# A change to a kernel

A Trainium2 kernel in raw Bass. Each change is traced through the code before it is run; then its result is given, and at the end why.

## The inputs

From the reference program:

~~~python
D_MODEL = 1024
BATCH = 1
SEQ = 1024
DEPTH = 2
RET_HEADS = 4
RET_DK = 128
RET_DV = 256
RET_CHUNK = 128
RET_THETA = 10000.0
DIL_HEADS = 8
DIL_HD = 64
DIL_PAIRS = ((128, 1), (512, 4), (2048, 16))
DIL_BLOCK = 128
ROPE_THETA = 500000.0
ROPE_DIMS = DIL_HD // 4
GDN_HEADS = 8
GDN_DK = 128
GDN_DV = 128
GDN_CHUNK = 64
GDN_CONV = 4
D_FF = 2816
FFN_CONV = 3
DN_ALPHA = (2.0 * DEPTH) ** 0.25
DN_BETA = (8.0 * DEPTH) ** -0.25
EPS = 1e-5
N_EVEN = (DEPTH + 1) // 2
N_ODD = DEPTH // 2
RET_QK_W = RET_HEADS * RET_DK
RET_V_W = RET_HEADS * RET_DV
DIL_W = DIL_HEADS * DIL_HD
EV_IN = 2 * RET_QK_W + 2 * RET_V_W + 3 * DIL_W
EV_MIX = RET_V_W + DIL_W
GDN_W = GDN_HEADS * GDN_DK
OD_IN = 4 * GDN_W + 2 * GDN_HEADS
kernel_name = "hybrid_retention_dilated_gdn_deepnorm"
F32 = jnp.float32
_drawn_inputs = setup_inputs
def setup_inputs(seed: int = 0) -> dict:
    key = jax.random.key(seed)
    ks = jax.random.split(key, 20)
    nrm = lambda kk, shape, scale: jax.random.normal(kk, shape, F32) * scale
    x = nrm(ks[0], (BATCH, SEQ, D_MODEL), 1.0)
    start = jax.random.randint(ks[1], (BATCH, 1), 0, 4096, dtype=jnp.int32)
    positions = start + jnp.arange(SEQ, dtype=jnp.int32)[None, :]
    ev_w_in = nrm(ks[2], (N_EVEN, D_MODEL, EV_IN), D_MODEL ** -0.5)
    ev_w_out = nrm(ks[3], (N_EVEN, EV_MIX, D_MODEL), EV_MIX ** -0.5 * DN_BETA)
    od_w_in = nrm(ks[4], (N_ODD, D_MODEL, OD_IN), D_MODEL ** -0.5)
    od_conv_w = nrm(ks[5], (N_ODD, GDN_CONV, 3 * GDN_W), GDN_CONV ** -0.5)
    od_a_log = jnp.log(jax.random.uniform(ks[6], (N_ODD, GDN_HEADS), F32, 1.0, 16.0))
    dt = jnp.exp(jax.random.uniform(ks[7], (N_ODD, GDN_HEADS), F32, math.log(1e-3), math.log(1e-1)))
    od_dt_bias = dt + jnp.log(-jnp.expm1(-dt))
    od_norm_w = 1.0 + nrm(ks[8], (N_ODD, GDN_DV), 0.02)
    od_w_out = nrm(ks[9], (N_ODD, GDN_W, D_MODEL), GDN_W ** -0.5 * DN_BETA)
    ffn_w_up = nrm(ks[10], (DEPTH, D_MODEL, 2 * D_FF), D_MODEL ** -0.5)
    ffn_conv_w = nrm(ks[11], (DEPTH, FFN_CONV, 2 * D_FF), FFN_CONV ** -0.5)
    ffn_conv_b = nrm(ks[12], (DEPTH, 2 * D_FF), 0.01)
    ffn_w_down = nrm(ks[13], (DEPTH, D_FF, D_MODEL), D_FF ** -0.5 * DN_BETA)
    ln1_g = 1.0 + nrm(ks[14], (DEPTH, D_MODEL), 0.02)
    ln1_b = nrm(ks[15], (DEPTH, D_MODEL), 0.01)
    ln2_g = 1.0 + nrm(ks[16], (DEPTH, D_MODEL), 0.02)
    ln2_b = nrm(ks[17], (DEPTH, D_MODEL), 0.01)
    return {"x": x, "positions": positions, "ev_w_in": ev_w_in, "ev_w_out": ev_w_out,
            "od_w_in": od_w_in, "od_conv_w": od_conv_w, "od_a_log": od_a_log,
            "od_dt_bias": od_dt_bias, "od_norm_w": od_norm_w, "od_w_out": od_w_out,
            "ffn_w_up": ffn_w_up, "ffn_conv_w": ffn_conv_w, "ffn_conv_b": ffn_conv_b,
            "ffn_w_down": ffn_w_down, "ln1_g": ln1_g, "ln1_b": ln1_b,
            "ln2_g": ln2_g, "ln2_b": ln2_b}
def setup_inputs(seed=0):
    import zlib
    import numpy as np
    out = dict(_drawn_inputs(seed))
    spreads = {}
    factors = {'od_norm_w': 24.525, 'ffn_conv_b': 8.0, 'ln1_b': 3.571, 'ln2_b': 3.768}
    for name, (base, spread) in spreads.items():
        noise = np.random.default_rng([zlib.crc32(name.encode()), seed]).standard_normal(out[name].shape)
        drawn = base * np.exp(spread * noise) if base else spread * noise
        out[name] = __import__('jax').numpy.asarray(drawn.astype(out[name].dtype))
    for name, factor in factors.items():
        out[name] = (out[name] * factor).astype(out[name].dtype)
    return out
~~~

## The kernel

This version passes the check below. Parts that the changes do not touch are left out, as marked.

~~~python
from contextlib import ExitStack
import numpy as np
import concourse.bass as bass
import concourse.mybir as mybir
from concourse.alu_op_type import AluOpType as ALU
P = 128
SEQ = 1024
D = 1024
TT = SEQ // P
KD = D // P
NB = 512
HALF_T = TT // 2
HALF = SEQ // 2
RET_HEADS, RET_DK, RET_DV = 4, 128, 256
# ... lines 15 to 22 left out
D_FF = 2816
KF = D_FF // P
# ... lines 25 to 34 left out
class Scope:
    def __init__(self, nc, ctx, prefix):
        self.nc, self.ctx, self.prefix, self.sems = nc, ctx, prefix, []
        ctx.callback(self.clear)
    def sbuf(self, name, shape, dt=F32, side=None):
        return self.ctx.enter_context(self.nc.sbuf_tensor(f"{self.prefix}_{name}", shape, dt, side=side))
    def psum(self, name, shape, dt=F32):
        return self.ctx.enter_context(self.nc.psum_tensor(f"{self.prefix}_{name}", shape, dt))
    def sem(self, name):
        self.sems.append(self.nc.alloc_semaphore(name=f"{self.prefix}_{name}"))
        return self.sems[-1]
# ... lines 46 to 49 left out
def f32(ap):
    return ap.bitcast(F32)
# ... lines 52 to 54 left out
class Beside:
    def __init__(self, **steps):
        self.steps = steps
# ... lines 58 to 60 left out
class Ahead:
    def __init__(self, sc, name, place, cuts, sources, n_in):
        self.place, self.sources = place, sources
        self.w_in = [sc.sem(f"{name}_w_in{s}") for s in range(n_in)]
        self.hi_ready = sc.sem(f"{name}_hi_ready")
        self.lo_ready = sc.sem(f"{name}_lo_ready")
        width = 2 * D // cuts
        self.cuts = [slice(i * width, (i + 1) * width) for i in range(cuts)]
    def load(self, sp):
        width = 2 * D // len(self.sources)
        for i, source in enumerate(self.sources):
            sp.dma_start(self.place[2][:, i * width:(i + 1) * width], source).then_inc(self.w_in[i], 16)
    def split_hi(self, act):
        hi, lo, raw = self.place
        for sem in self.w_in[:len(self.sources)]:
            act.wait_ge(sem, 16)
        for cut in self.cuts:
            act.copy(hi[:, cut], raw[:, cut]).then_inc(self.hi_ready, 1)
    def split_lo(self, dve):
        hi, lo, raw = self.place
        for i, cut in enumerate(self.cuts):
            dve.wait_ge(self.hi_ready, i + 1)
            dve.tensor_tensor(lo[:, cut], raw[:, cut], f32(hi[:, cut]), ALU.subtract).then_inc(self.lo_ready, 1)
class AheadRows:
    def __init__(self, top, name, raw, hi, lo, dram, weights):
        self.raw, self.hi, self.lo, self.dram, self.weights = raw, hi, lo, dram, weights
        self.a_in = [top.sem(f"{name}_a_in{s}") for s in range(2)]
    def load(self, sp):
        for s in range(2):
            sp.dma_start(self.raw[:, s], self.dram[s, :, 0:HALF]).then_inc(self.a_in[s], 16)
    def split_hi(self, act):
        for s in range(2):
            act.wait_ge(self.a_in[s], 16)
            act.copy(self.hi[:, s], self.raw[:, s]).then_inc(self.weights.hi_ready, 1)
    def split_lo(self, dve):
        for s in range(2):
            dve.wait_ge(self.weights.hi_ready, s + 3)
# ... lines 98 to 125 stand in the diff
            act.copy(self.hi[:, 2 * s:2 * s + 2], self.raw[:, 2 * s:2 * s + 2]).then_inc(self.a_hi_done, 1)
    def split_lo(self, dve):
        for s in range(2):
            cut = slice(2 * s, 2 * s + 2)
            dve.wait_ge(self.a_hi_done, s + 1)
            dve.tensor_tensor(self.lo[:, cut], self.raw[:, cut], f32(self.hi[:, cut]), ALU.subtract).then_inc(self.a_lo_done, 1)
class Late:
    FIRST = 6
    def __init__(self, y, gain_b, bias_b, stats, mean_var, rstd, power, ident, out, hi, raw, total, half=False):
        self.total, self.blocks = total, (1,) if half else (0, 1)
        self.y, self.gain_b, self.bias_b, self.stats, self.mean_var = y, gain_b, bias_b, stats, mean_var
        self.rstd, self.power, self.ident, self.out, self.hi, self.raw = rstd, power, ident, out, hi, raw
        self.last = TT - 1
# ... lines 139 to 145 left out
    def place(self, t):
        return self.places[(t - self.FIRST) % 2]
    def normalize(self, dve):
# ... lines 149 to 155 left out
        dve.wait_ge(self.stats_done, len(self.blocks))
# ... lines 157 to 176 left out
    def copy(self, act):
        for t in range(self.FIRST, TT):
            tok = slice(t * P, (t + 1) * P)
            turned = self.place(t).rearrange("p (k t) -> p k t", t=P)
            act.wait_ge(self.turned, t - self.FIRST + 1)
            act.copy(self.hi[:, :, tok], turned).then_inc(self.hi_copied, 1)
            act.copy(self.raw[:, :, tok], turned).then_inc(self.raw_copied, 1)
# ... lines 184 to 194 left out
class FirstChunk:
    def __init__(self, nc, top, spare, below):
        W = RET_HEADS * RET_DK
# ... lines 198 to 211 left out
    def place(self, sc):
        sc.sbuf("first", [P, 10 * SEQ])
# ... lines 214 to 243 left out
class DeltaFirst:
    def __init__(self, nc, top):
# ... lines 246 to 256 left out
    def place(self, sc):
        H = GDN_HEADS
        sc.sbuf("first_chunk", [P, 10 * H * P + (LEVELS + 1) * BLK])
# ... lines 260 to 270 left out
def project_tokens(nc, name, xhi, xlo, w, n_tiles, out, x_dram=None, beside=None, func=ACT.Copy,
                   stored=None, first=None, places=None):
    with ExitStack() as ctx:
        sc = Scope(nc, ctx, name)
# ... lines 275 to 283 left out
        w_in = first.w_in if first else [sc.sem(f"w_in{s}") for s in range(2)]
# ... lines 285 to 291 left out
        KH = KD // 2
        if x_dram is not None:
            x_raw = sc.sbuf("x_raw", [P, KD, SEQ])
# ... lines 295 to 334 left out
            def split_hi(n, with_x=False, done=0):
                for k in range(done, KD):
                    if k % KH == 0:
                        act.wait_ge(w_in[k // KH], 16 * n + 16)
                    act.wait_ge(w_used, KD * n + k + 1)
                    act.copy(at(w_hi, k), w_raw[:, k]).then_inc(hi_ready, 1)
                    if with_x:
                        split_x(0, k)
# ... lines 343 to 375 left out
            def split_lo(n, with_x=False, done=0):
                for k in range(done, KD):
                    dve.wait_ge(hi_ready, KD * n + k + 1)
                    dve.tensor_tensor(at(w_lo, k), w_raw[:, k], f32(at(w_hi, k)), ALU.subtract).then_inc(lo_ready, 1)
                    if with_x:
                        split_x(0, k)
# ... lines 382 to 426 left out
def project_pairs(nc, name, xhi, xlo, w, n_tiles, out, x_dram, beside, stored, chunk, factor, cos, sin, ident):
    KH = KD // 2
    ORDER = 7
    GROUPS = (n_tiles - 1) // 2
    PLAIN = KD
    with ExitStack() as ctx:
        sc = Scope(nc, ctx, name)
# ... lines 434 to 442 left out
        w_in = [sc.sem(f"w_in{b}") for b in range(4)]
# ... lines 444 to 450 left out
        prod_done = sc.sem("prod_done")
# ... lines 452 to 456 left out
        toks = [slice(0, HALF), slice(HALF, SEQ)]
# ... lines 458 to 653 left out
        def _(dve):
# ... lines 655 to 670 left out
            def split_lo(g, i):
                p = ORDER * g + i
                for k in range(KH):
                    dve.wait_ge(hi_ready, PLAIN + KH * p + k + 1)
                    dve.tensor_tensor(w_lo[:, p % 2, k], source(i)[:, k], f32(w_hi[:, p % 2, k]), ALU.subtract
                                      ).then_inc(lo_ready, 1)
# ... lines 677 to 688 left out
            def add(g, i):
                p = ORDER * g + i
                for t in range(HALF_T):
                    if i == 1:
                        kept, made, side = stage, ORDER * g + 1, 1
                        dve.wait_ge(copied, 4 * HALF_T * g + t + 1)
                    elif i == 4:
                        kept, made, side = stage, ORDER * g + 3, 3
                        dve.wait_ge(copied, 4 * HALF_T * g + 2 * HALF_T + t + 1)
                    else:
                        kept, made, side = u2, ORDER * g + 5, 5
# ... lines 700 to 747 left out
def ffn_up(nc, kept, xhi, xlo, x_raw, w_raw, w, taps_dram, h_dram, h_stored, first, places, following, rows, ident, late=None):
    KH = KD // 2
    PLAIN = 2
    ORDER = 7
    LAST = KF - 1
    with ExitStack() as ctx:
# ... lines 754 to 763 stand in the diff
        taps_in = sc.sem("taps_in")
        first_in, first_hi, first_lo = first.w_in[0], first.hi_ready, first.lo_ready
# ... lines 766 to 774 left out
        prod_done = sc.sem("prod_done")
        u1_done, u2_done, u3_done, u4_done = (sc.sem(f"u{n}_done") for n in range(1, 5))
        c11_done, c12_done, c21_done, c22_done = (kept.sem(f"c{e}_done") for e in (11, 12, 21, 22))
        tap_done = kept.sem("tap_done")
        tap_added = kept.sem("tap_added")
        gate_done = kept.sem("gate_done")
        up_done = kept.sem("up_done")
        h_done = kept.sem("h_done")
        SUMMED = (2, 1, 3)
        W = KF - PLAIN
        toks = [slice(0, HALF), slice(HALF, SEQ)]
# ... lines 786 to 833 left out
        def gate_up(dve, j):
            dve.wait_ge(gate_done, 2 * j + 2)
            dve.wait_ge(up_done, j + 1)
            if j >= PLAIN:
                dve.wait_ge(h_stored[j % 2], 16 * (j // 2))
# ... lines 839 to 843 left out
        def _(sp):
# ... lines 845 to 853 left out
            for m in range(W):
                store_h(sp, m)
                if m + 2 < W:
                    sp.wait_ge(lo_done, ORDER * (m + 1))
                    load_raw(m + 4)
            sp.wait_ge(lo_done, ORDER * W)
# ... lines 860 to 868 stand in the diff
            def whole(j, cuts):
                pe.wait_ge(first_lo, j + 1)
                done = {(g, f): 0 for g in range(2) for f in range(2)}
                for n, (g, f, ks) in enumerate(cuts):
                    for k in ks:
                        for ww, xx in ((whole_hi, xhi), (whole_hi, xlo), (whole_lo, xhi)):
                            mm = pe.matmul(acc[:, j, g, toks[f]], ww[j][:, g, k], xx[:, k, toks[f]],
# ... lines 876 to 940 left out
        def _(act):
# ... lines 942 to 998 left out
            for m in range(W):
# ... lines 1000 to 1007 left out
                if more:
                    split_hi(m + 1, 4)
# ... lines 1010 to 1016 stand in the diff
                    last_tap(act, m + PLAIN, 1)
        @block.vector
        def _(dve):
# ... lines 1020 to 1033 left out
            def first_difference_lo(k):
                dve.wait_ge(t_hi_done, 3 * KH + k + 1)
                dve.tensor_tensor(xlo[:, k, toks[1]], piece(0, k), f32(xhi[:, k, toks[1]]), ALU.subtract).then_inc(t_lo_done, 1)
# ... lines 1037 to 1050 left out
            def split_lo(m, i):
                dve.wait_ge(hi_done, ORDER * m + i + 1)
                if i == 5:
                    dve.wait_ge(sums_done, 4 * m + 4)
                dve.tensor_tensor(slot(1, i), source(m, i), f32(slot(0, i)), ALU.subtract).then_inc(lo_done, 1)
# ... lines 1056 to 1167 left out
def project_out(nc, name, a, k_tiles, w, resid, gain, bias, ident, out, hi=None, place=None,
                first=None, following=None, rows=None, a_stored=None, lead=None, raw=None, spread=False, more=None):
    with ExitStack() as ctx:
        sc = Scope(nc, ctx, name)
        w_raw = sc.sbuf("w_raw", [P, 2, D])
        w_hi, w_lo = (part.rearrange("p (s n) -> p s n", s=2) for part in place[:2])
        if rows:
            a_raw, a_hi, a_lo, a_in = rows.raw, rows.hi, rows.lo, rows.a_in
# ... lines 1176 to 1198 left out
        w_in = first.w_in if first else [sc.sem(f"w_in{s}") for s in range(2)]
# ... lines 1200 to 1222 left out
        EARLY = Late.FIRST if more else TT
        OWN = TT - 1 if more else TT
# ... lines 1225 to 1263 left out
            def load(step, k, s, hf):
                sp.wait_ge(lo_ready, 2 * step + 2)
                sp.dma_start(w_raw[:, s], w[ds(k, 1)].rearrange("a p n -> (a p) n")).then_inc(w_in[s], 16)
                if rows:
                    load_a(k, s, hf)
# ... lines 1269 to 1432 left out
        def _(dve):
            dve.sem_inc(lo_ready, 4)
            dve.memset(power[:], -0.5).then_inc(power_set, 1)
            def split_lo(hf, k, s):
                step = hf * k_tiles + k
                dve.wait_ge(hi_ready, 2 * step + 1)
                dve.tensor_tensor(a_lo[:, s], a_part(k, s, hf), f32(a_hi[:, s]), ALU.subtract).then_inc(lo_ready, 1)
                dve.wait_ge(hi_ready, 2 * step + 2)
                dve.tensor_tensor(w_lo[:, s], w_raw[:, s], f32(w_hi[:, s]), ALU.subtract).then_inc(lo_ready, 1)
# ... lines 1442 to 1469 left out
            def finish(t):
                dve.wait_ge(centred, in_turn(t))
                dve.wait_ge(rstd_done, t + 1)
                dve.scalar_tensor_tensor(out=y[:, t], in0=y[:, t], scalar=rstd[:, t], in1=bias_b[:],
                                         op0=ALU.mult, op1=ALU.add).then_inc(finished[0], 1)
# ... lines 1475 to 1540 left out
def project_blocks(nc, name, w, resid, gain, bias, out, one, first, rows, a_stored, lead, lent, space=None, turning=None):
    KH = KF // 2
    BLOCKS = (KH + 1) // 2
    ORDER = 7
    CHUNKS = ORDER * BLOCKS
    ENDING = 3
    PAIRS = 2 * BLOCKS
    P1, P7, P6, P4, P5, P2, P3 = range(ORDER)
    with ExitStack() as ctx:
        sc = Scope(nc, ctx, name)
        with ExitStack() as shared:
            w_kept = Scope(nc, shared, name).sbuf("w_kept", [P, KH, HALF])
# ... lines 1553 to 1555 left out
        sc.sbuf("rest", [P, HALF])
        y = sc.sbuf("y", [P, TT, D])
        stats = sc.sbuf("stats", [P, TT, 2, 6])
# ... lines 1559 to 1577 stand in the diff
        a_hi_done, a_lo_done, w_hi_done, w_lo_done = rows.a_hi_done, rows.a_lo_done, first.w_hi_done, first.w_lo_done
        a_sum, w_sum = sc.sem("a_sum"), sc.sem("w_sum")
# ... lines 1580 to 1583 left out
        rstd_ready, rstd_done = sc.sem("rstd_ready"), sc.sem("rstd_done")
        centred, finished = sc.sem("centred"), sc.sem("finished")
        turned, raw_copied = sc.sem("turned"), sc.sem("raw_copied")
        stored = sc.sem("stored")
        dram = rows.dram
        LEFT, RIGHT = slice(0, NB), slice(NB, 2 * NB)
        FIRST_TOKS, LAST_TOKS = slice(0, HALF), slice(HALF, SEQ)
        def block(c):
            i, s = divmod(c, BLOCKS)
            return (s - 1) % BLOCKS if i == P3 else s
        def size(j):
            return min(2, KH - 2 * j)
        def kept(x, j):
            return x[:, 2 * j:2 * j + size(j)]
        def place(q):
            if q < PAIRS:
                return (6, 8, 0, 2, 4, 6)[q // 2] + q % 2
            return (q - PAIRS) % 6
        def last_in(q):
            return [e for e in range(q) if place(e) == place(q)]
        def ring(q, j):
            e = place(q)
            return (w_lent[:, e] if e < TT else y[:, 2 * e - 12:2 * e - 10, RIGHT])[:, 0:size(j)]
        def ring_of(c):
            i, s = divmod(c, BLOCKS)
            return 2 * s + 1 if i == P7 else BLOCKS * (2 + (P4, P5, P2, P3).index(i)) + s
        def slot(c):
            s = c % 4
            if s < 2:
                cut = slice(2 * s, 2 * s + 2)
                return rows.hi[:, cut], rows.lo[:, cut], first.hi[:, cut], first.lo[:, cut]
            if s == 3:
                return ending if c == CHUNKS - ENDING else own
            hi, lo = (part.rearrange("p (x k n) -> p x k n", x=2, n=HALF) for part in one[:2])
            return hi[:, 0], lo[:, 0], hi[:, 1], lo[:, 1]
        def a_source(c):
            i, j = c // BLOCKS, block(c)
            return kept(a_raw if i in (P4, P5, P2) else a_kept, j)
        def w_source(c):
            i, j = c // BLOCKS, block(c)
            return kept(w_kept, j) if i in (P1, P6) else ring(ring_of(c), j)
        def tile(n, t):
            half, cols = ((1, LEFT), (0, RIGHT), (0, LEFT), (0, LEFT), (0, RIGHT), (1, LEFT), (1, RIGHT))[n]
            return y[:, HALF_T * half + t, cols]
        def bank(i, t):
            return acc[:, 1 if i in (P1, P6, P5, P3) else 0, t]
        def turn_place(t):
            return acc[:, 0, t % 2 * 2:t % 2 * 2 + 2].rearrange("p b n -> p (b n)").rearrange("p (k t) -> p k t", t=P)
        if turning:
            ident, hi, raw, following = turning
        def wait_ring(eng, q):
            eng.wait_ge(w_in[place(q)], 16 * (len(last_in(q)) + 1))
        code = ctx.enter_context(nc.Block())
        @code.sync
        def _(sp):
            def load_a_kept(j):
                sp.dma_start(kept(a_kept, j), dram[:, 2 * j:2 * j + size(j), LAST_TOKS]).then_inc(a_kept_in[j], 16)
            def load_w_kept(j):
                sp.dma_start(kept(w_kept, j), w[:, 2 * j:2 * j + size(j), LEFT]).then_inc(w_kept_in[j], 16)
            def load_a(use, j):
                if use == 1:
                    sp.wait_ge(a_sum, j + 1)
                if use > 1:
                    sp.wait_ge(a_lo_done, BLOCKS * (P4 if use == 2 else P5) + j + 1)
                k = 2 * j + (0, KH, 0, KH)[use]
                toks = (FIRST_TOKS, FIRST_TOKS, LAST_TOKS, LAST_TOKS)[use]
                sp.dma_start(kept(a_raw, j), dram[:, k:k + size(j), toks]).then_inc(a_in[j], 16)
            def load_ring(q):
                if last_in(q):
                    before = last_in(q)[-1]
                    if before < PAIRS:
                        sp.wait_ge(w_sum, before + 1)
                        if before % 2:
                            sp.wait_ge(w_lo_done, BLOCKS * P7 + before // 2 + 1)
                    else:
                        sp.wait_ge(w_lo_done, BLOCKS * P4 + before - PAIRS + 1)
                if q < 2 * BLOCKS:
                    j, down, cols = q // 2, (KH, 0)[q % 2], RIGHT
                else:
                    n, s = divmod(q - 2 * BLOCKS, BLOCKS)
                    j = block(BLOCKS * (P4, P5, P2, P3)[n] + s)
                    down, cols = KH, (LEFT, RIGHT, LEFT, RIGHT)[n]
                k = 2 * j + down
# ... lines 1667 to 1681 stand in the diff
                load_ring(2 * j)
                load_ring(2 * j + 1)
            for t in range(HALF_T, TT):
                sp.dma_start(y[:, t, LEFT], resid[t * P:(t + 1) * P, LEFT]).then_inc(left_in, 16)
# ... lines 1686 to 1696 left out
            sp.wait_ge(w_sum, 4)
            sp.wait_ge(w_lo_done, BLOCKS * P7 + 2)
# ... lines 1699 to 1704 left out
            sp.wait_ge(w_sum, 3 * BLOCKS + 2)
# ... lines 1706 to 1754 left out
        def _(pe):
# ... lines 1756 to 1779 left out
            def turn(t):
                pe.wait_ge(finished, t + 1)
                if t < 2:
                    pe.wait_ge(added, HALF_T * (P2 + 1))
# ... lines 1784 to 1803 left out
        def _(dve):
            dve.memset(power[:], -0.5).then_inc(power_set, 1)
            def sum_a(i, j):
                n = (P7, P6, P5, P2).index(i)
                if i == P7:
                    dve.wait_ge(a_kept_in[j], 16)
                if n > 0:
                    dve.wait_ge(a_sum, BLOCKS * (n - 1) + j + 1)
                dve.wait_ge(a_in[j], 16 * (n + 1))
                of, held = kept(a_kept, j), kept(a_raw, j)
                if i == P7:
                    if j > 1:
                        dve.wait_ge(a_lo_done, BLOCKS * P1 + j + 1)
                    dve.tensor_tensor(of, of, held, ALU.subtract).then_inc(a_sum, 1)
                elif i == P6:
                    dve.wait_ge(a_lo_done, BLOCKS * P7 + j + 1)
                    dve.tensor_tensor(of, held, of, ALU.subtract).then_inc(a_sum, 1)
                elif i == P5:
                    dve.tensor_tensor(held, of, held, ALU.add).then_inc(a_sum, 1)
                else:
                    dve.tensor_tensor(of, held, of, ALU.subtract).then_inc(a_sum, 1)
            def first_sums_w(j):
                wait_ring(dve, 2 * j)
                wait_ring(dve, 2 * j + 1)
                dve.tensor_tensor(ring(2 * j + 1, j), ring(2 * j, j), ring(2 * j + 1, j), ALU.subtract).then_inc(w_sum, 1)
                dve.wait_ge(w_sum, 2 * j + 1)
                dve.wait_ge(w_kept_in[j], 16)
                dve.wait_ge(w_lo_done, BLOCKS * P1 + j + 1)
                dve.tensor_tensor(kept(w_kept, j), kept(w_kept, j), ring(2 * j + 1, j), ALU.add).then_inc(w_sum, 1)
            def sum_w(i, j):
                q = BLOCKS * (2 if i == P4 else 3) + j
                wait_ring(dve, q)
                dve.wait_ge(w_sum, 2 * j + 2)
                dve.tensor_tensor(ring(q, j), ring(q, j), kept(w_kept, j), ALU.subtract).then_inc(w_sum, 1)
            def split_lo(c):
                ah, al, wh, wl = (part[:, 0:size(block(c))] for part in slot(c))
                dve.wait_ge(a_hi_done, c + 1)
                dve.tensor_tensor(al, a_source(c), f32(ah), ALU.subtract).then_inc(a_lo_done, 1)
                dve.wait_ge(w_hi_done, c + 1)
                dve.tensor_tensor(wl, w_source(c), f32(wh), ALU.subtract).then_inc(w_lo_done, 1)
            def add(n, t):
# ... lines 1845 to 1855 left out
                if n in (P4, P5, P2):
                    dve.wait_ge(added, HALF_T * {P4: P6, P5: P7, P2: P1}[n] + t + 1)
# ... lines 1858 to 1872 left out
            def finish(t):
                dve.wait_ge(centred, t + 1)
                dve.wait_ge(rstd_done, t + 1)
                dve.scalar_tensor_tensor(out=y[:, t], in0=y[:, t], scalar=rstd[:, t], in1=bias_b,
                                         op0=ALU.mult, op1=ALU.add).then_inc(finished, 1)
            lead.run("vector", dve)
            for c in range(2, CHUNKS):
# ... lines 1880 to 1893 left out
                if c in (BLOCKS * P3 - 1, BLOCKS * P3):
                    early = 0 if c < BLOCKS * P3 else 2
                    for t in (early, early + 1):
                        dve.wait_ge(added, HALF_T * P5 + t + 1)
# ... lines 1898 to 1905 left out
            for t in range(2, HALF_T):
                centre(t)
                finish(t)
            for t in range(HALF_T):
                dve.wait_ge(added, HALF_T * P2 + t + 1)
                half_stats(HALF_T + t, 0)
            for t in range(HALF_T, OWN):
                add(P3, t - HALF_T)
# ... lines 1914 to 1923 stand in the diff
            for t in range(OWN):
                pool.wait_ge(rstd_ready, t + 1)
                pool.tensor_tensor(rstd[:, t], rstd[:, t], power[:], ALU.pow).then_inc(rstd_done, 1)
        if turning:
            return Late(y, gain_b, bias_b, stats, mean_var, rstd, power, ident, out, hi, raw, bank(P3, HALF_T - 1), half=True)
def block_half(sc, name, part, side=None):
    held = sc.sbuf(name, [P, KF // 2, HALF], side=side)
    return held, [sc.sbuf(f"own_{part}_{half}", [P, 2, HALF], F32R, side=side) for half in ("hi", "lo")]
def project_heads(nc, name, a, w, resid, gain, bias, ident, out, hi, raw, place, first, following, held, a_held):
    ENDING = 4
    STEPS = 2 * KD - ENDING
    EARLY, OWN = Late.FIRST, TT - 1
    PLACE = (0, 0, 0, 1, 0, 1)
    with ExitStack() as ctx:
        sc = Scope(nc, ctx, name)
# ... lines 1939 to 1952 left out
        w_in = [sc.sem(f"w_in{s}") for s in range(2)]
# ... lines 1954 to 1957 left out
        w_hi_done, w_lo_done = sc.sem("w_hi_done"), sc.sem("w_lo_done")
# ... lines 1959 to 1973 left out
        def half(step):
# ... lines 1975 to 2161 left out
        half = np.arange(n_rot // 2, dtype=np.float32)
# ... lines 2163 to 2237 left out
    H, W = RET_HEADS, RET_HEADS * RET_DK
# ... lines 2239 to 2243 left out
        sc = Scope(nc, ctx, "ret")
# ... lines 2245 to 2522 left out
        sc = Scope(nc, ctx, "dil")
# ... lines 2524 to 2529 left out
        part = sc.sbuf("part", [P, 2, H, DIL_OUT])
# ... lines 2531 to 2535 left out
        top = sc.sbuf("top", [P, 2, H])
# ... lines 2537 to 2804 left out
def conv_tokens(nc, name, xhi, xlo, x_raw, w_raw, w, taps_dram, ident, n_tiles, feat, out, sumsq, first, places, following, stored, late):
    QK, Q = 2 * GDN_HEADS, GDN_HEADS
    KH = KD // 2
    PLAIN = 2
    ORDER = 7
    BANKS = 6
    PAIRS = n_tiles // 2
    W = PAIRS - PLAIN
# ... lines 2813 to 2815 left out
        sc = Scope(nc, ctx, name)
        c, conv, rows = (x_raw[:, 2 * n:2 * n + 2] for n in range(3))
        rows = rows.rearrange("p s (t n) -> p s t n", n=P)
# ... lines 2819 to 2839 left out
        prod_done = sc.sem("prod_done")
# ... lines 2841 to 2850 left out
        toks = [slice(0, HALF), slice(HALF, SEQ)]
# ... lines 2852 to 3151 left out
            def split_lo(m, i):
                dve.wait_ge(hi_done, ORDER * m + i + 1)
                if i == 5:
                    dve.wait_ge(sums_done, 4 * m + 4)
                dve.tensor_tensor(slot(1, i), source(m, i), f32(slot(0, i)), ALU.subtract).then_inc(lo_done, 1)
# ... lines 3157 to 3262 left out
    KH = KD // 2
    ORDER = 7
    with ExitStack() as ctx:
        sc = Scope(nc, ctx, name)
        b11, b21 = (sc.sbuf(f"raw{n}", [P, KH, NB]) for n in (11, 21))
        kept = sc.sbuf("kept", [P, HALF_T, NB])
# ... lines 3269 to 3273 left out
        w_in = {n: sc.sem(f"w_in{n}") for n in (11, 21, 12, 22)}
        hi_ready, lo_ready = sc.sem("hi_ready"), sc.sem("lo_ready")
        w_summed = sc.sem("w_summed")
        prod_done = sc.sem("prod_done")
# ... lines 3278 to 3281 left out
        toks = [slice(0, HALF), slice(HALF, SEQ)]
# ... lines 3283 to 3354 left out
            def split_hi(p):
                if p >= 2:
                    act.wait_ge(prod_done, HALF_T * (p - 1))
                if p in (1, 5):
                    act.wait_ge(w_in[21 if p == 1 else 22], 16)
                for k in range(KH):
                    if p in (2, 3, 4, 6):
                        act.wait_ge(w_summed, {3: 1, 2: 2, 4: 3, 6: 4}[p])
                    act.copy(w_hi[p % 2][:, k], source(p)[:, k]).then_inc(hi_ready, 1)
# ... lines 3364 to 3404 left out
            def split_lo(p):
                for k in range(KH):
                    dve.wait_ge(hi_ready, KH * (p - 1) + k + 1)
                    dve.tensor_tensor(w_lo[p % 2][:, k], source(p)[:, k], f32(w_hi[p % 2][:, k]), ALU.subtract).then_inc(lo_ready, 1)
# ... lines 3409 to 3451 left out
    rows = sc.sbuf("rows", [4 * H, SEQ])
    shared = lent[2][0:4 * H]
    turned_gc = sc.sbuf("turned_gc", [TT * H, P])
    c_next = sc.sbuf("c_next", [P, TT, H])
    half = sc.sbuf("half", [P, TT, H])
# ... lines 3457 to 3503 left out
    def split_hi(act):
        act.wait_ge(loaded, 48)
        act.copy(w_hi[:], w_raw[:]).then_inc(split, 1)
# ... lines 3507 to 3530 left out
    def split_lo(dve):
        dve.wait_ge(split, 1)
        dve.tensor_tensor(w_lo[:], w_raw[:], f32(w_hi[:]), ALU.subtract).then_inc(split, 1)
# ... lines 3534 to 3596 left out
    first = -((r // 2 == j // 2) & (r < j)).astype(np.float32)
# ... lines 3598 to 3611 left out
        sc = Scope(nc, ctx, "gdn")
        chunk.place(sc)
        x, x_t, gc_row, first, joins = chunk.x, chunk.x_t, chunk.gc_row, chunk.first, chunk.joins
# ... lines 3615 to 3637 left out
        hidden = sc.sbuf("hidden", [P, P])
# ... lines 3639 to 4144 left out
def build(nc, t, out):
    def dram(name, shape):
# ... lines 4147 to 4153 left out
    hidden = dram("hidden", [KF, P, SEQ])
# ... lines 4155 to 4157 left out
    def split_operand(ctx, name, ending=False):
        sc = Scope(nc, ctx, name)
        hi = sc.sbuf("hi", [P, KD, SEQ], F32R, side="right")
        if not ending:
            return hi, sc.sbuf("lo", [P, KD, SEQ], F32R, side="right")
        with ExitStack() as shared:
            more = Scope(nc, shared, name)
# ... lines 4165 to 4178 stand in the diff
        hi = sc.sbuf("hi", [P, KD, SEQ], F32R, side="right")
# ... lines 4180 to 4186 stand in the diff
        sc = Scope(nc, ctx, name)
        lo, hi = (sc.sbuf(part, [P, 2 * D], F32R, side="right") for part in ("lo", "hi"))
        return [hi, lo, raw]
    def first_rows(top, name, w, place):
        return Ahead(top, name, place, 2, [k_rows(w)[s] for s in range(2)], 2)
    def up_weights(ctx, name):
# ... lines 4193 to 4196 left out
        sc = Scope(nc, ctx, name)
        a_hi, a_lo = (sc.sbuf(f"a_{part}", [P, 2, HALF], F32R) for part in ("hi", "lo"))
        a_raw = sc.sbuf("a_raw", [P, 2, HALF])
# ... lines 4200 to 4202 left out
        sc = Scope(nc, ctx, name)
        hi = sc.sbuf("open_hi", [P, 4, HALF], F32R)
# ... lines 4205 to 4209 left out
    with ExitStack() as top_ctx:
        top = Scope(nc, top_ctx, "top")
# ... lines 4212 to 4218 left out
        h_stored = [[top.sem(f"h{layer}_stored{s}") for s in range(2)] for layer in range(2)]
# ... lines 4220 to 4224 left out
        x_ctx = top_ctx.enter_context(ExitStack())
        with ExitStack() as inner:
# ... lines 4227 to 4239 left out
            opened = open_rows(ctx, "ffn0")
            turned_ctx = ctx.enter_context(ExitStack())
# ... lines 4242 to 4244 left out
            retention(nc, hp, hp_stored, t["ret_mask"], chunk_decay, ident, cos, sin, mixed, dil_q, dil_k, chunk)
        dilated(nc, hp, t["dil_masks"], ident, parts, dil_q, dil_k, mixed)
# ... lines 4247 to 4258 stand in the diff
        x_ctx.close()
        with ExitStack() as x2_ctx:
# ... lines 4261 to 4282 left out
        with ExitStack() as shared:
            w_raw, _, a_held = up_weights(shared, "ffn1")
        opened = open_rows(top_ctx, "ffn1")
# ... lines 4286 to 4296 stand in the diff
        x_ctx.close()
        project_blocks(nc, "ffn1_down", t["ffn_down1"].rearrange("(k p) n -> p k n", p=P), x3, t["ln2_g"][1:2], t["ln2_b"][1:2],
                       out, one, down_first, rows, h_stored[1], rest, mixed)
def load_constants(nc, pairs):
    with ExitStack() as ctx:
# ... lines 4302 to 4351 left out
~~~

## The check

Each version is built for the chip and then run in the instruction-level simulator with its race detector on. The run must end, and the outputs must be finite and agree with the reference within bounds. A version can fail by a data race, a semaphore race, a deadlock, NaN or inf, wrong values, a read of memory that it has not written, or a refusal by the build. The simulator fills memory that was never written with NaN and refuses most reads of bytes that still belong to an earlier tile. The race detector takes semaphore waits and drains, with what follows from them, as order. Queue order serves between TensorE's matmuls and transposes, except in the row-tile case below; on another engine it does not order a compute instruction's write after an earlier compute instruction's read, whatever the distance. It also counts as data races, when nothing orders them, two engines on one PSUM bank and 32-partition quadrant, reads included; two matmuls from different row tiles of one tiling mode into one bank and quadrant; and two Pool instructions in which different Q7 cores both read or both write the same 16 partitions, the cores being counted from each operand's start partition. A wait on an engine's compute instruction covers its earlier compute instructions. Most reads of SBUF or PSUM bytes last written under another tensor's name are refused, padding included.

## Change 1, to the kernel above

~~~diff
--- before.py
+++ after.py
@@ -98,28 +98,42 @@
             dve.tensor_tensor(self.lo[:, s], self.raw[:, s], f32(self.hi[:, s]), ALU.subtract).then_inc(self.weights.lo_ready, 1)
 class OpeningWeights:
     def __init__(self, top, name, place, w):
-        self.hi, self.lo, self.raw = (part.rearrange("p (k n) -> p k n", n=HALF) for part in place)
+        self.hi, self.lo = (part.rearrange("p (k n) -> p k n", n=HALF) for part in place[:2])
         self.w = w
-        self.w_in = [top.sem(f"{name}_w_open{s}") for s in range(2)]
+        self.kept_in = [top.sem(f"{name}_w_kept_in{j}") for j in range(4)]
+        self.ring_in = [top.sem(f"{name}_w_ring_in{e}") for e in (6, 7)]
         self.w_hi_done, self.w_lo_done = top.sem(f"{name}_w_hi_done"), top.sem(f"{name}_w_lo_done")
-    def load(self, sp, s):
-        sp.dma_start(self.raw[:, 2 * s:2 * s + 2], self.w[:, 2 * s:2 * s + 2, 0:HALF]).then_inc(self.w_in[s], 16)
-    def split_hi(self, act):
-        for s in range(2):
-            act.wait_ge(self.w_in[s], 16)
-            act.copy(self.hi[:, 2 * s:2 * s + 2], self.raw[:, 2 * s:2 * s + 2]).then_inc(self.w_hi_done, 1)
+    def place(self, sc):
+        with ExitStack() as shared:
+            self.raw = Scope(sc.nc, shared, sc.prefix).sbuf("w_early", [P, 2, 4, HALF])
+    def load(self, sp, j):
+        cut = slice(2 * j, 2 * j + 2)
+        sp.dma_start(self.raw[:, j // 2, 2 * (j % 2):2 * (j % 2) + 2], self.w[:, cut, 0:HALF]).then_inc(self.kept_in[j], 16)
+    def load_ring(self, sp):
+        KH = KF // 2
+        for q, k in enumerate((KH, 0)):
+            sp.dma_start(self.ring[q], self.w[:, k:k + 2, HALF:2 * HALF]).then_inc(self.ring_in[q], 16)
+    def split_hi(self, act, s):
+        act.wait_ge(self.kept_in[s], 16)
+        act.copy(self.hi[:, 2 * s:2 * s + 2], self.raw[:, 0, 2 * s:2 * s + 2]).then_inc(self.w_hi_done, 1)
     def split_lo(self, dve, s):
         cut = slice(2 * s, 2 * s + 2)
         dve.wait_ge(self.w_hi_done, s + 1)
-        dve.tensor_tensor(self.lo[:, cut], self.raw[:, cut], f32(self.hi[:, cut]), ALU.subtract).then_inc(self.w_lo_done, 1)
+        dve.tensor_tensor(self.lo[:, cut], self.raw[:, 0, cut], f32(self.hi[:, cut]), ALU.subtract).then_inc(self.w_lo_done, 1)
 class OpeningRows:
-    def __init__(self, top, name, raw, hi, lo, dram):
+    def __init__(self, top, name, raw, hi, lo, dram, kept):
         self.raw, self.hi, self.lo, self.dram = raw, hi, lo, dram
         self.a_in = [top.sem(f"{name}_a_open{s}") for s in range(2)]
+        self.kept = kept[:, 0:4].rearrange("p k (f t) -> p (k f) t", f=2)
+        self.kept_in = [top.sem(f"{name}_a_kept_in{j}") for j in range(4)]
         self.a_hi_done, self.a_lo_done = top.sem(f"{name}_a_hi_done"), top.sem(f"{name}_a_lo_done")
     def load(self, sp):
         for s in range(2):
             sp.dma_start(self.raw[:, 2 * s:2 * s + 2], self.dram[:, 2 * s:2 * s + 2, HALF:SEQ]).then_inc(self.a_in[s], 16)
+    def load_kept(self, sp):
+        for j in range(4):
+            cut = slice(2 * j, 2 * j + 2)
+            sp.dma_start(self.kept[:, cut], self.dram[:, cut, HALF:SEQ]).then_inc(self.kept_in[j], 16)
     def split_hi(self, act):
         for s in range(2):
             act.wait_ge(self.a_in[s], 16)
@@ -754,10 +768,13 @@
         sc = Scope(nc, ctx, kept.prefix + "_tiles")
         c, conv, h = (x_raw[:, 2 * n:2 * n + 2] for n in range(3))
         sums = x_raw[:, 6:8].rearrange("p a (k n) -> p (a k) n", n=P).rearrange("p (i k) n -> p i k n", k=KH)
+        ring = [x_raw[:, e].rearrange("p (k n) -> p k n", n=HALF) for e in (6, 7)]
         taps = kept.sbuf("taps", [P, KF, 2, FFN_CONV + 1])
         kept.sbuf("align", [P, 16])
+        following.place(sc)
         t_hi = sc.sbuf("t_hi", [P, 3, KH, HALF], F32R)
         t_lo = sc.sbuf("t_lo", [P, 3, KH, HALF], F32R)
+        following.ring = ring
         u1, u2, u3, u4 = (sc.sbuf(f"u{n}", [P, HALF]) for n in range(1, 5))
         acc = sc.psum("acc", [P, 2, 2, SEQ])
         bank = acc[:].rearrange("p s g (f t) -> p (s g f) t", f=2)
@@ -860,9 +877,17 @@
             for s in range(2):
                 sp.wait_ge(h_stored[s], 32)
             rows.load(sp)
+            following.load_ring(sp)
+            sp.wait_ge(prod_done, ORDER * (W - 1) + 2)
+            for j in range(2):
+                following.load(sp, j)
             for s in range(2):
-                sp.wait_ge(prod_done, ORDER * (W - 1) + 2 + s)
-                following.load(sp, s)
+                sp.wait_ge(h_stored[s], 64)
+            sp.wait_ge(prod_done, ORDER * (W - 1) + 3)
+            rows.load_kept(sp)
+            sp.wait_ge(prod_done, ORDER * (W - 1) + 4)
+            for j in range(2, 4):
+                following.load(sp, j)
             store_h(sp, KF - 2)
         @block.tensor
         def _(pe):
@@ -1010,7 +1035,9 @@
                     split_hi(m + 1, 5)
                 else:
                     rows.split_hi(act)
-                    following.split_hi(act)
+                    for s in range(2):
+                        act.wait_ge(prod_done, ORDER * m + 2 + s)
+                        following.split_hi(act, s)
                 if more:
                     last_tap(act, m + PLAIN, 0)
                     split_hi(m + 1, 6)
@@ -1559,19 +1586,21 @@
         mean_var = sc.sbuf("mean_var", [P, TT, 2])
         rstd = sc.sbuf("rstd", [P, TT, 1])
         power = sc.sbuf("power", [P, 1])
-        sc.sbuf("align", [P, 39])
         ending.append(sc.sbuf("ending3", [P, 2, HALF], F32R))
         if space:
             a_kept, a_raw, own = space
         else:
+            sc.sbuf("align", [P, 6 * 32])
             (a_kept, own_a), (a_raw, own_w) = block_half(sc, "a_kept", "a"), block_half(sc, "a_raw", "w")
             own = own_a + own_w
         acc = sc.psum("acc", [P, 2, HALF_T, NB])
         w_lent = lent.rearrange("p e (k n) -> p e k n", n=HALF)
         OWN = TT - 1 if turning else TT
         EARLY = Late.FIRST if turning else 0
-        a_kept_in, w_kept_in, a_in = ([sc.sem(f"{part}_in{j}") for j in range(BLOCKS)] for part in ("a_kept", "w_kept", "a"))
-        w_in = [sc.sem(f"w_in{e}") for e in range(TT + 2)]
+        a_kept_in, w_kept_in = (early + [sc.sem(f"{part}_in{j}") for j in range(4, BLOCKS)]
+                                for part, early in (("a_kept", rows.kept_in), ("w_kept", first.kept_in)))
+        a_in = [sc.sem(f"a_in{j}") for j in range(BLOCKS)]
+        w_in = [first.ring_in[e - 6] if e in (6, 7) else sc.sem(f"w_in{e}") for e in range(TT + 2)]
         left_in, whole_in, right_in = sc.sem("left_in"), sc.sem("whole_in"), sc.sem("right_in")
         affine_in = sc.sem("affine_in")
         power_set = sc.sem("power_set")
@@ -1667,15 +1696,14 @@
                 sp.dma_start(ring(q, j), w[:, k:k + size(j), cols]).then_inc(w_in[place(q)], 16)
             for s in range(2):
                 sp.wait_ge(a_stored[s], 16 * (BLOCKS))
-            for j in range(2, BLOCKS):
+            for j in range(4, BLOCKS):
                 load_a_kept(j)
                 load_w_kept(j)
             for j in range(2):
-                load_a_kept(j)
                 load_a(0, j)
-                load_ring(2 * j)
-                load_ring(2 * j + 1)
-                load_w_kept(j)
+                if j > 0:
+                    load_ring(2 * j)
+                    load_ring(2 * j + 1)
             lead.run("sync", sp)
             for j in range(2, 4):
                 load_a(0, j)
@@ -1914,10 +1942,12 @@
                 dve.wait_ge(added, HALF_T * (P3 - 1) + t + 1)
                 half_stats(t, 1)
                 tile_moments(t, 2 * HALF_T + t + 1)
+                if t > HALF_T:
+                    finish(t - 1)
+                if turning and t == HALF_T + 1:
+                    following.split_lo(dve)
                 centre(t)
-                finish(t)
-                if turning and t == HALF_T:
-                    following.split_lo(dve)
+            finish(OWN - 1)
         @code.gpsimd
         def _(pool):
             pool.wait_ge(power_set, 1)
@@ -4165,14 +4195,21 @@
             w_more = [more.sbuf(f"w_{part}_more", [P, 2, D], F32R, side="right") for part in ("hi", "lo")]
             a_more = [more.sbuf(f"a_{part}_more", [P, 2, HALF], F32R, side="right") for part in ("hi", "lo")]
             raw_more = more.sbuf("w_raw_more", [P, 2, D], side="right")
-        return hi, sc.sbuf("lo", [P, KD, SEQ], F32R, side="right"), w_more + a_more + [raw_more]
+        kept = kept_early(name)
+        return hi, sc.sbuf("lo", [P, KD, SEQ], F32R, side="right"), w_more + a_more + [raw_more], kept
+    def kept_early(name):
+        with ExitStack() as shared:
+            return Scope(nc, shared, name).sbuf("kept_early", [P, KD, SEQ], side="right")
     def split_blocks(ctx, name):
         sc = Scope(nc, ctx, name)
         with ExitStack() as shared:
             a_raw, own_w = block_half(Scope(nc, shared, name), "a_raw", "w", "right")
         hi = sc.sbuf("hi", [P, KD, SEQ], F32R, side="right")
         with ExitStack() as shared:
-            a_kept, own_a = block_half(Scope(nc, shared, name), "a_kept", "a", "right")
+            blocks = Scope(nc, shared, name)
+            own_a = [blocks.sbuf(f"own_a_{half}", [P, 2, HALF], F32R, side="right") for half in ("hi", "lo")]
+            blocks.sbuf("own_a_rest", [P, HALF], side="right")
+            a_kept = blocks.sbuf("a_kept", [P, KF // 2, HALF], side="right")
         return hi, sc.sbuf("lo", [P, KD, SEQ], F32R, side="right"), (a_kept, a_raw, own_a + own_w)
     def held_operand(ctx, name):
         sc = Scope(nc, ctx, name)
@@ -4180,7 +4217,8 @@
         with ExitStack() as shared:
             held = Scope(nc, shared, name)
             w_held = [held.sbuf(f"w_{part}_held", [P, KD // 2, D], F32R, side="right") for part in ("hi", "lo")]
-        return hi, sc.sbuf("lo", [P, KD, SEQ], F32R, side="right"), w_held
+        kept = kept_early(name)
+        return hi, sc.sbuf("lo", [P, KD, SEQ], F32R, side="right"), w_held, kept
     def weight_place(ctx, name):
         with ExitStack() as shared:
             raw = Scope(nc, shared, name).sbuf("raw", [P, 2 * D], side="right")
@@ -4247,12 +4285,12 @@
         turned_ctx.close()
         one, two = weight_place(places_ctx, "one"), weight_place(places_ctx, "two")
         up_first = first_up(top, "ffn0_up", t["ffn_up0"], two)
-        hi, lo, more = split_operand(x_ctx, "ffn0_x", True)
+        hi, lo, more, kept = split_operand(x_ctx, "ffn0_x", True)
         late = project_out(nc, "even_out", mixed, EV_MIX // P, k_rows(t["ev_w_out"]), t["x"],
                            t["ln1_g"][0:1], t["ln1_b"][0:1], ident, x1, hi, place=one, following=up_first,
                            raw=mixed[:, 0:KD], more=more)
         down_first = OpeningWeights(top, "ffn0_down", two, t["ffn_down0"].rearrange("(k p) n -> p k n", p=P))
-        rows = OpeningRows(top, "ffn0_down", *opened, hidden.rearrange("k p t -> p k t"))
+        rows = OpeningRows(top, "ffn0_down", *opened, hidden.rearrange("k p t -> p k t"), kept)
         up = Scope(nc, ctx, "ffn0_up")
         rest = ffn_up(nc, up, hi, lo, mixed[:, 0:KD], w_raw, t["ffn_up0"], t["ffn_taps0"], hidden, h_stored[0], up_first,
                       (two, one), down_first, rows, ident, late)
@@ -4286,11 +4324,11 @@
         two = weight_place(top_ctx, "four")
         up_first = first_up(top, "ffn1_up", t["ffn_up1"], two)
         x_ctx = top_ctx.enter_context(ExitStack())
-        hi, lo, held = held_operand(x_ctx, "ffn1_x")
+        hi, lo, held, kept = held_operand(x_ctx, "ffn1_x")
         late = project_heads(nc, "odd_out", mixed, k_rows(t["od_w_out"]), x2, t["ln1_g"][1:2], t["ln1_b"][1:2],
                              ident, x3, hi, mixed, one, out_first, up_first, held, a_held)
         down_first = OpeningWeights(top, "ffn1_down", two, t["ffn_down1"].rearrange("(k p) n -> p k n", p=P))
-        rows = OpeningRows(top, "ffn1_down", *opened, hidden.rearrange("k p t -> p k t"))
+        rows = OpeningRows(top, "ffn1_down", *opened, hidden.rearrange("k p t -> p k t"), kept)
         up = Scope(nc, top_ctx, "ffn1_up")
         rest = ffn_up(nc, up, hi, lo, mixed, w_raw, t["ffn_up1"], t["ffn_taps1"], hidden, h_stored[1], up_first,
                       (two, one), down_first, rows, ident, late)
~~~

### Trace

1. The hunks, in order.
- OpeningWeights: `raw` becomes a freed-scope tensor `w_early` [P,2,4,HALF]; new sems `kept_in[0..3]`, `ring_in`; `load(j)`, `load_ring`, `split_hi(s)`.
- OpeningRows: view `kept[:, 0:4]` as [P,8,512], sems `kept_in`, `load_kept`.
- ffn_up allocation: `ring` on `x_raw[:, 6]`, `x_raw[:, 7]`; `following.place(sc)` before `t_hi`.
- ffn_up sync: ring loads, four weight loads, `load_kept`; waits on `prod_done`, `h_stored`.
- ffn_up scalar: `prod_done` waits before each `split_hi`.
- project_blocks allocation: `align` resized and moved into `else`; `a_kept_in`, `w_kept_in`, `w_in[6]`, `w_in[7]` reuse the early sems.
- project_blocks sync: kept loads only for j = 4, 5; ring loads 0, 1 removed.
- project_blocks vector tail: `finish` delayed one tile.
- build: `kept_early` [P,8,1024] on the right side, `split_blocks` reordered, `kept` passed on.

2. Constants. KF = 22, W = 20, `ORDER * (W - 1)` = 133. In project_blocks KH = 11, BLOCKS = 6, P1 = 0, P7 = 1. A [P,2,HALF] fp32 block is 4 KiB per partition.

3. Aliases. `w_early` is freed at once and `t_hi` comes next, so `w_early` (16 KiB) lies over `t_hi` (24 KiB): `raw[:, 0]` over `t_hi[:, 0]`, `raw[:, 1]` over `t_hi[:, 1]`. `kept_early` is freed before `lo` is allocated, so it lies over `xlo`; `kept[:, 0:4]` is `xlo[:, 0:4]`, 16 KiB. `ring` is exactly the bytes of `sums`.

4. Who writes blocks 0..3 of `w_kept` under that name? project_blocks allocates `Scope(nc, shared, name).sbuf("w_kept", [P, KH, HALF])` with name "ffn0_down", giving `ffn0_down_w_kept`. The printed DMA that writes it is `load_w_kept(j)`: `sp.dma_start(kept(w_kept, j), ...)`. The old code ran it for j = 2..5 and then 0, 1. The new loop is `for j in range(4, BLOCKS)`, and the call in `range(2)` is gone. Blocks 0..3 (rows 0..7, 16 KiB) are now loaded only by `following.load`, into `self.raw`, whose name is `sc.prefix` + "_w_early", that is `ffn0_up_tiles_w_early`. These are two separate `sbuf_tensor` allocations in two functions.

5. Readers of those rows. `w_source(c)` returns `kept(w_kept, j)` for i in (P1, P6). Chunks 0 and 1 are split in ffn_up from `self.raw`, under the writer's own name, after `act.wait_ge(self.kept_in[s], 16)`; those two close. Chunk c = 2: i = P1, j = 2, source `w_kept[:, 4:6]`. `split_lo(2)` issues `dve.tensor_tensor(wl, w_source(c), f32(wh), ...)`, and the ScalarE hi copy (left out) precedes it through `w_hi_done`. The last writer of those bytes is the DMA `load(sp, 2)` into `raw[:, 1, 0:2]` under `w_early` if the addresses match, or some older tensor if not. `first_sums_w(0)` likewise reads `kept(w_kept, 0)` as an input before any write under that name. In both layouts the bytes were last written under another tensor's name, and the check refuses such a read.

6. The same question for `a_kept`. `load_a_kept` now runs for j = 4, 5 only. `a_source(2)` for P1 is `kept(a_kept, 2)`, rows 4:6. For ffn0 `a_kept` comes from `split_blocks`; for ffn1 it is `ffn1_down_a_kept` from `block_half`. The early data is written by `load_kept` under `ffn0_x_kept_early` or `ffn1_x_kept_early`. The reorder in `split_blocks` (4 + 4 + 2 KiB, then 22 KiB, total 32 KiB over `lo`) places `a_kept` at the low end of the right-side slot, so the addresses are meant to coincide. The names do not. This is a second refused read, in the same chunk c = 2.

7. Ring. `place(0)` = 6, `place(1)` = 7; `ring(0, 0)` is `w_lent[:, 6]`, and `lent` is passed `mixed`, the tensor behind `x_raw`. Source for q = 0: k = KH = 11, RIGHT; q = 1: k = 0, RIGHT. `load_ring` uses `(KH, 0)` and `HALF:2 * HALF`, which agrees. Writer and reader share one tensor here. `wait_ring(dve, 0)` needs `w_in[6]` ≥ 16, given by `ring_in[0]`; q = 10 reuses place 6 after `w_sum` ≥ 1 and raises it to 32, matching `16 * (len(last_in(q)) + 1)`.

8. Is the ring DMA ordered after the last use of `sums`? SP has waited `lo_done` ≥ 140 = 7·20. `split_lo(19, 5)` waits `sums_done` ≥ 80, and each `split_lo` waits `hi_done`, so the writes to `sums` and the split reads finish first. Other readers of `sums` would be in lines left out.

9. Is `load(sp, 0..1)` into `t_hi[:, 0]` ordered after TensorE's reads? It waits `prod_done` ≥ 135; `load(sp, 2..3)` into `t_hi[:, 1]` waits ≥ 137; `load_kept` into `xlo[:, 0:4]` waits ≥ 136. Products 133..139 belong to m = 19. Which operand each product reads is left out, so a race with products 135..139 can be neither shown nor closed from the printed lines. This comes before step 5 in time.

10. The removed waits. The old SP waits `prod_done` ≥ 135, 136 guarded `place[2]`, which aliases the hi/lo slots of `two`, and through `w_in` they also guarded the ScalarE write to `self.hi`. The new `act.wait_ge(prod_done, ORDER * m + 2 + s)` with m = 19 gives 135, 136 and restores that guard. `split_lo` follows through `w_hi_done` ≥ s + 1.

11. `h_stored` ≥ 64. `load_kept` reads `hidden` rows 0..7, four stores per parity, 4·16 = 64; the old 32 matches rows 0..3. By then the loop has issued 20 stores, ten per semaphore. Several stores share one semaphore, but `gate_up` waits `16 * (j // 2)` before the next `h` of that parity exists, so one is in flight at a time and 64 has one meaning. No deadlock: TensorE products 135..137 need nothing from these SP lines as printed.

12. Early semaphores. `kept_in` sit in `top`, get 16 once, and are waited at 16 (`dve.wait_ge(a_kept_in[j], 16)`, `w_kept_in[j]`). Each layer has its own set. Counts are unchanged.

13. Vector tail, OWN = 7 for ffn0. t = 4: `centre(4)`. t = 5: `finish(4)`, `split_lo`, `centre(5)`. t = 6: `finish(5)`, `centre(6)`. Then `finish(6)`. `finish(4)` waits `centred` ≥ 5 and `rstd_done` ≥ 5, both produced from t = 4. `finished` still counts in tile order, and `following.split_lo` still comes after `finish(4)`, so `turn(4)` is not blocked. With OWN = 8 the last call is `finish(7)`.

14. Space. `w_early` and `kept_early` are freed at once and fit under larger successors; the new `align` adds 768 B against 156 B. Twenty early semaphores are added to `top` over two layers; the full total cannot be formed.

15. Weighing. Steps 5 and 6 give a fault on every schedule: chunk 2 of `ffn0_down` reads `a_kept[:, 4:6]` and `w_kept[:, 4:6]`, whose bytes were last written under `kept_early` and `w_early`. The race of step 9 would be met earlier but is only possible, and the staggered thresholds 135, 136, 137 suggest it was counted. The forecast is a refused read of bytes that belong to another tensor.

Verdict before the run: it reads memory that it has not written, or goes out of bounds (chance of passing: 10 in 100).

### Result

The version read memory that it had not written, or went out of bounds.

~~~text
RuntimeError: Attempt to read data for sbuf tensor odd_x_a_kept (id: 128) accessed memory that's potentially conflicting with
  - ffn0_x_kept_early (line 40, 
~~~

## Why change 1 failed

Another version passed the same check. Against the failing version (the hunks that bear on the fault; 2 others are left out):

~~~diff
--- before.py
+++ after.py
@@ -106,6 +106,7 @@
     def place(self, sc):
         with ExitStack() as shared:
             self.raw = Scope(sc.nc, shared, sc.prefix).sbuf("w_early", [P, 2, 4, HALF])
+        self.kept = self.raw.rearrange("p a k n -> p (a k) n")
     def load(self, sp, j):
         cut = slice(2 * j, 2 * j + 2)
         sp.dma_start(self.raw[:, j // 2, 2 * (j % 2):2 * (j % 2) + 2], self.w[:, cut, 0:HALF]).then_inc(self.kept_in[j], 16)
@@ -1615,6 +1616,7 @@
         turned, raw_copied = sc.sem("turned"), sc.sem("raw_copied")
         stored = sc.sem("stored")
         dram = rows.dram
+        a_blocks, w_blocks, a_others = (rows.kept, a_kept), (first.kept, w_kept), (a_raw, a_raw)
         LEFT, RIGHT = slice(0, NB), slice(NB, 2 * NB)
         FIRST_TOKS, LAST_TOKS = slice(0, HALF), slice(HALF, SEQ)
         def block(c):
@@ -1623,7 +1625,8 @@
         def size(j):
             return min(2, KH - 2 * j)
         def kept(x, j):
-            return x[:, 2 * j:2 * j + size(j)]
+            early, later = x
+            return (early if j < len(rows.kept_in) else later)[:, 2 * j:2 * j + size(j)]
         def place(q):
             if q < PAIRS:
                 return (6, 8, 0, 2, 4, 6)[q // 2] + q % 2
@@ -1647,10 +1650,10 @@
             return hi[:, 0], lo[:, 0], hi[:, 1], lo[:, 1]
         def a_source(c):
             i, j = c // BLOCKS, block(c)
-            return kept(a_raw if i in (P4, P5, P2) else a_kept, j)
+            return kept(a_others if i in (P4, P5, P2) else a_blocks, j)
         def w_source(c):
             i, j = c // BLOCKS, block(c)
-            return kept(w_kept, j) if i in (P1, P6) else ring(ring_of(c), j)
+            return kept(w_blocks, j) if i in (P1, P6) else ring(ring_of(c), j)
         def tile(n, t):
             half, cols = ((1, LEFT), (0, RIGHT), (0, LEFT), (0, LEFT), (0, RIGHT), (1, LEFT), (1, RIGHT))[n]
             return y[:, HALF_T * half + t, cols]
@@ -1838,7 +1841,7 @@
                 if n > 0:
                     dve.wait_ge(a_sum, BLOCKS * (n - 1) + j + 1)
                 dve.wait_ge(a_in[j], 16 * (n + 1))
-                of, held = kept(a_kept, j), kept(a_raw, j)
+                of, held = kept(a_blocks, j), kept(a_others, j)
                 if i == P7:
                     if j > 1:
                         dve.wait_ge(a_lo_done, BLOCKS * P1 + j + 1)
@@ -1857,12 +1860,12 @@
                 dve.wait_ge(w_sum, 2 * j + 1)
                 dve.wait_ge(w_kept_in[j], 16)
                 dve.wait_ge(w_lo_done, BLOCKS * P1 + j + 1)
-                dve.tensor_tensor(kept(w_kept, j), kept(w_kept, j), ring(2 * j + 1, j), ALU.add).then_inc(w_sum, 1)
+                dve.tensor_tensor(kept(w_blocks, j), kept(w_blocks, j), ring(2 * j + 1, j), ALU.add).then_inc(w_sum, 1)
             def sum_w(i, j):
                 q = BLOCKS * (2 if i == P4 else 3) + j
                 wait_ring(dve, q)
                 dve.wait_ge(w_sum, 2 * j + 2)
-                dve.tensor_tensor(ring(q, j), ring(q, j), kept(w_kept, j), ALU.subtract).then_inc(w_sum, 1)
+                dve.tensor_tensor(ring(q, j), ring(q, j), kept(w_blocks, j), ALU.subtract).then_inc(w_sum, 1)
             def split_lo(c):
                 ah, al, wh, wl = (part[:, 0:size(block(c))] for part in slot(c))
                 dve.wait_ge(a_hi_done, c + 1)
~~~

The rule comes from the check and the message: most reads of SBUF or PSUM bytes last written under another tensor's name are refused.

`rows.load_kept(sp)` writes rows 0..7 through `self.kept`, a view of `ffn0_x_kept_early`. `project_blocks` now runs `load_a_kept(j)` only for `j in range(4, BLOCKS)`, rows 8..10, yet `a_source` and `sum_a` still read `kept(a_kept, j)` for j = 0..3 through `odd_x_a_kept`. The message names these two tensors, so they overlap. It names no instruction; the reader is likely the hi copy of chunk 2 (rows 4:6) or `sum_a` at P7. In the original kernel `load_a_kept` ran for all six blocks, so every row was written under the reader's name.

The repair builds `a_blocks` as `(rows.kept, a_kept)`, and `kept` picks `early if j < len(rows.kept_in)`. Blocks 0..3 are then read through the tensor that the DMA wrote. That cures the fault. `first.kept` and `w_blocks` do the same for `w_kept`, the second fault, which the passing version does not have; its failure alone was not run.

A chip would read the right data only if each pair of tensors lines up row for row, which depends on allocations that are left out.

The trace in hindsight. Step 6 decided it: `a_kept` read, `kept_early` written. It missed that `sum_a` also reads rows 0..3, so "chunk c = 2" as first read rests on left-out loop lines.

Step 10 is false in "aliases the hi/lo slots of `two`": `raw` is 8 KiB and `lo` is allocated next, so it covers `lo` alone. Step 14 is false in "larger successors" for `kept_early`: it and `lo` are both 32 KiB. Its 768 B for `align` hold only on the `else` path, where no `space` is passed; with `space` the old 156 B simply go.

Steps 4, 7 and 13 guessed the left-out ffn0 call; steps 8, 9 and 11 rested on left-out lines. The printed hunks of the repair leave the waits at 135, 136, 137 unchanged, and it passes; unless one of the two hunks left out touches them, that closes the race of step 9 for the simulator.

To carry over. When a load moves into an earlier phase and lands in a freed-scope tensor that aliases the later one, list every later read of those rows and check that it goes through the handle that the DMA wrote.
